# A change to a kernel

A Trainium2 kernel in Tile. Each change is traced through the code before it is run; then its result is given, and at the end why.

## The reference

~~~python
import numpy as np
def setup_inputs():
    batch, n_heads, seq_t, seq_s, channels = 8, 12, 512, 512, 64
    return {
        "x": np.random.randn(batch, n_heads, seq_t, channels).astype(np.float32),
        "y": np.random.randn(batch, n_heads, seq_s, channels).astype(np.float32),
    }
def reference(x: np.ndarray, y: np.ndarray) -> np.ndarray:
    return np.einsum('bhtc,bhsc->bhts', x, y).astype(np.float32)
import numpy as _np_drawn
_drawn = setup_inputs
def setup_inputs():
    _np_drawn.random.seed(105514959)
    return _drawn()
~~~

## The kernel

This version passes the check below.

~~~python
from contextlib import ExitStack
import concourse.bass as bass
import concourse.tile as tile
from concourse import bass_utils, mybir
from concourse._compat import with_exitstack
from concourse.masks import make_identity
@with_exitstack
def kernel_body(
    ctx: ExitStack,
    tc: tile.TileContext,
    x: bass.AP,
    y: bass.AP,
    out: bass.AP,
):
    nc = tc.nc
    B, H, T, C = x.shape
    _, _, S, _ = y.shape
    P = 128
    G = 4
    Q = P // G
    R = T // Q
    NG = B * H // G
    K = R // 2
    fp32 = mybir.dt.float32
    bf16 = mybir.dt.bfloat16
    assert C * 2 == P and S == T and R == 16
    xv = x.rearrange("b h t c -> (b h t c)").rearrange("(g p n) -> g p n", p=P, n=R * C)
    yv = y.rearrange("b h t c -> (b h t c)").rearrange("(g p n) -> g p n", p=P, n=R * C)
    ov = out.rearrange("b h t s -> (b h t s)").rearrange("(g p n) -> g p n", p=P, n=R * S)
    const = ctx.enter_context(tc.tile_pool(name="const", bufs=1))
    lpool = ctx.enter_context(tc.tile_pool(name="lpool", bufs=6))
    bpool = ctx.enter_context(tc.tile_pool(name="bpool", bufs=2))
    tpool = ctx.enter_context(tc.tile_pool(name="tpool", bufs=2))
    opool = ctx.enter_context(tc.tile_pool(name="opool", bufs=4))
    ptpool = ctx.enter_context(tc.tile_pool(name="ptpsum", bufs=2, space=bass.MemoryType.PSUM))
    pmpool = ctx.enter_context(tc.tile_pool(name="pmpsum", bufs=3, space=bass.MemoryType.PSUM))
    loaded = {}
    def load(g):
        xs = lpool.tile([P, R * C], fp32)
        ys = lpool.tile([P, R * C], fp32)
        nc.sync.dma_start(ys, yv[g])
        nc.sync.dma_start(xs, xv[g])
        loaded[g] = (xs, ys)
    for g in range(6):
        load(g)
    ident = const.tile([P, P], bf16)
    make_identity(nc, ident)
    def prepare(g, made):
        xs, ys = loaded.pop(g)
        yb = bpool.tile([P, R, 2, C], bf16)
        nc.gpsimd.tensor_copy(
            yb, ys.rearrange("p (r c) -> p r c", c=C).unsqueeze(2).to_broadcast([P, R, 2, C])
        )
        xb = bpool.tile([P, R * C], bf16)
        nc.gpsimd.tensor_copy(xb, xs)
        if g + 6 < NG:
            load(g + 6)
        yield
        yT = tpool.tile([P, G * Q, R], bf16)
        xT = tpool.tile([P, K, P], bf16)
        for half in range(2):
            pt = ptpool.tile([P, K, P], bf16)
            for k in range(K):
                nc.tensor.transpose(
                    pt[:, k, :], yb[:, half * K + k].rearrange("p a c -> p (a c)"), ident
                )
            dst = yT[:, :, half * K:(half + 1) * K].rearrange("p n k -> p k n")
            if half == 0:
                nc.vector.tensor_copy(dst, pt)
            else:
                nc.scalar.activation(dst, pt, mybir.ActivationFunctionType.Copy)
            yield
        pt = ptpool.tile([P, K, P], bf16)
        for k in range(K):
            nc.tensor.transpose(pt[:, k, :], xb[:, k * P:(k + 1) * P], ident)
        nc.vector.tensor_copy(xT, pt)
        made[g] = (xT, yT.rearrange("p n k -> p (n k)"))
        yield
    made = {}
    for _ in prepare(0, made):
        pass
    for g in range(NG):
        xT, yT = made.pop(g)
        steps = prepare(g + 1, made) if g + 1 < NG else iter(())
        ot = opool.tile([P, R, S], fp32)
        edge = g == 0 or g == NG - 1
        for k in range(K):
            if k % 2 == 0:
                next(steps, None)
            pm = pmpool.tile([P, 2, S], fp32)
            for h in range(G):
                for par in range(2):
                    nc.tensor.matmul(
                        pm[h * Q:(h + 1) * Q, par, :],
                        xT[par * C:(par + 1) * C, k, h * Q:(h + 1) * Q],
                        yT[par * C:(par + 1) * C, h * S:(h + 1) * S],
                        start=True, stop=True,
                    )
            if k % 2 == 0:
                nc.scalar.activation(ot[:, 2 * k:2 * k + 2, :], pm, mybir.ActivationFunctionType.Copy)
            else:
                nc.vector.tensor_copy(ot[:, 2 * k:2 * k + 2, :], pm)
            if edge and k % 2 == 1:
                a, b = (2 * k - 2) * S, (2 * k + 2) * S
                nc.sync.dma_start(ov[g][:, a:b], ot.rearrange("p r s -> p (r s)")[:, a:b])
        if not edge:
            nc.sync.dma_start(ov[g], ot.rearrange("p r s -> p (r s)"))
_INS = ['x', 'y']
_OUTS = [((8, 12, 512, 512), 'float32')]
def kernel(**inputs):
    import numpy as _np
    import concourse.bacc as _bacc
    import concourse.tile as _tile
    from concourse import mybir as _mybir
    from concourse.bass_utils import run_bass_kernel_spmd as _run
    nc = _bacc.Bacc("TRN2", target_bir_lowering=False, num_devices=1)
    arrays, args = {}, []
    for name in _INS:
        a = _np.ascontiguousarray(inputs[name])
        if a.dtype.kind in "iu":
            a = a.astype(_np.int64)
        arrays[f"in_{name}_dram"] = a
        args.append(nc.dram_tensor(f"in_{name}_dram", a.shape, _mybir.dt.from_np(a.dtype), kind="ExternalInput").ap())
    for i, (shape, dtype) in enumerate(_OUTS):
        dt = _mybir.dt.from_np(_np.dtype(dtype))
        args.append(nc.dram_tensor(f"out_{i}_dram", shape, dt, kind="ExternalOutput").ap())
    with _tile.TileContext(nc) as tc:
        kernel_body(tc, *args)
    r = _run(nc, [arrays], core_ids=[0])
    got = tuple(r.results[0][f"out_{i}_dram"] for i in range(len(_OUTS)))
    return got[0]
~~~

## The check

Each version is built for the chip and then run in the instruction-level simulator with its race detector on. The run must end, and the outputs must be finite and agree with the reference within bounds. A version can fail by a data race, a semaphore race, a deadlock, NaN or inf, wrong values, a read of memory that it has not written, or a refusal by the build. The simulator fills memory that was never written with NaN and refuses most reads of bytes that still belong to an earlier tile. Tile gives a tile its slot at its first write; tiles of one tag take their slots in the order in which the code first writes them, while other ready work may be reordered; a deadlock over slots is found when the kernel is built. The race detector takes semaphore waits and drains, with what follows from them, as order. Queue order serves between TensorE's matmuls and transposes, except in the row-tile case below; on another engine it does not order a compute instruction's write after an earlier compute instruction's read, whatever the distance. It also counts as data races, when nothing orders them, two engines on one PSUM bank and 32-partition quadrant, reads included; two matmuls from different row tiles of one tiling mode into one bank and quadrant; and two Pool instructions in which different Q7 cores both read or both write the same 16 partitions, the cores being counted from each operand's start partition. A wait on an engine's compute instruction covers its earlier compute instructions. Most reads of SBUF or PSUM bytes last written under another tensor's name are refused, padding included.

## Change 1, to the kernel above

~~~diff
--- before.py
+++ after.py
@@ -21,90 +21,171 @@
     R = T // Q
     NG = B * H // G
     K = R // 2
+    BODY = 6
+    NL = 6
+    NO = 4
+    NT = 2
     fp32 = mybir.dt.float32
     bf16 = mybir.dt.bfloat16
-    assert C * 2 == P and S == T and R == 16
+    COPY = mybir.ActivationFunctionType.Copy
+    assert C * 2 == P and S == T and R == 16 and NG % BODY == 0
     xv = x.rearrange("b h t c -> (b h t c)").rearrange("(g p n) -> g p n", p=P, n=R * C)
     yv = y.rearrange("b h t c -> (b h t c)").rearrange("(g p n) -> g p n", p=P, n=R * C)
     ov = out.rearrange("b h t s -> (b h t s)").rearrange("(g p n) -> g p n", p=P, n=R * S)
-    const = ctx.enter_context(tc.tile_pool(name="const", bufs=1))
-    lpool = ctx.enter_context(tc.tile_pool(name="lpool", bufs=6))
-    bpool = ctx.enter_context(tc.tile_pool(name="bpool", bufs=2))
-    tpool = ctx.enter_context(tc.tile_pool(name="tpool", bufs=2))
-    opool = ctx.enter_context(tc.tile_pool(name="opool", bufs=4))
-    ptpool = ctx.enter_context(tc.tile_pool(name="ptpsum", bufs=2, space=bass.MemoryType.PSUM))
-    pmpool = ctx.enter_context(tc.tile_pool(name="pmpsum", bufs=3, space=bass.MemoryType.PSUM))
-    loaded = {}
-    def load(g):
-        xs = lpool.tile([P, R * C], fp32)
-        ys = lpool.tile([P, R * C], fp32)
-        nc.sync.dma_start(ys, yv[g])
-        nc.sync.dma_start(xs, xv[g])
-        loaded[g] = (xs, ys)
-    for g in range(6):
-        load(g)
-    ident = const.tile([P, P], bf16)
-    make_identity(nc, ident)
-    def prepare(g, made):
-        xs, ys = loaded.pop(g)
-        yb = bpool.tile([P, R, 2, C], bf16)
-        nc.gpsimd.tensor_copy(
-            yb, ys.rearrange("p (r c) -> p r c", c=C).unsqueeze(2).to_broadcast([P, R, 2, C])
-        )
-        xb = bpool.tile([P, R * C], bf16)
-        nc.gpsimd.tensor_copy(xb, xs)
-        if g + 6 < NG:
-            load(g + 6)
-        yield
-        yT = tpool.tile([P, G * Q, R], bf16)
-        xT = tpool.tile([P, K, P], bf16)
-        for half in range(2):
-            pt = ptpool.tile([P, K, P], bf16)
+    sb = ctx.enter_context(tc.tile_pool(name="sb", bufs=1))
+    ps = ctx.enter_context(tc.tile_pool(name="ps", bufs=1, space=bass.MemoryType.PSUM))
+    ident = sb.tile([P, P], bf16)
+    xs = sb.tile([P, NL, R * C], fp32)
+    ys = sb.tile([P, NL, R * C], fp32)
+    xb = sb.tile([P, NT, R * C], bf16)
+    yb = sb.tile([P, NT, R, 2, C], bf16)
+    xT = sb.tile([P, NT, K, P], bf16)
+    yT = sb.tile([P, NT, G * Q, R], bf16)
+    ot = sb.tile([P, NO, R, S], fp32)
+    pt = ps.tile([P, 2, K, P], bf16)
+    pm = ps.tile([P, 3, 2, S], fp32)
+    sem = {}
+    def S_(name):
+        if name not in sem:
+            sem[name] = tc.alloc_semaphore(name)
+        return sem[name]
+    def store_cuts(g):
+        n = 4 if g in (0, NG - 1) else 1
+        return [(i * R // n, (i + 1) * R // n) for i in range(n)]
+    landed = [0] * NG
+    for g in range(NG):
+        landed[g] = 16 * sum(len(store_cuts(i)) for i in range(g % NO, g + 1, NO))
+    with tc.tile_critical():
+        for name in ("ident", "yb", "xb", "T", "y0", "y1", "x", "ma", "mv", "oa", "ov"):
+            S_(name)
+        for i in range(NL):
+            S_(f"ldx{i}"), S_(f"ldy{i}")
+        for i in range(NO):
+            S_(f"st{i}")
+        for i in range(2):
+            S_(f"pt{i}")
+        for i in range(3):
+            S_(f"pm{i}")
+        def load(g):
+            i = g % NL
+            if g >= NL:
+                nc.sync.wait_ge(S_("y1"), g - NL + 1)
+                nc.sync.wait_ge(S_("x"), g - NL + 1)
+            nc.sync.dma_start(ys[:, i], yv[g]).then_inc(S_(f"ldy{i}"), 16)
+            nc.sync.dma_start(xs[:, i], xv[g]).then_inc(S_(f"ldx{i}"), 16)
+        for g in range(NL):
+            load(g)
+        done = 0
+        for g in range(NG):
+            o = ot[:, g % NO].rearrange("p r s -> p (r s)")
+            for a, b in store_cuts(g):
+                done += 1
+                nc.sync.wait_ge(S_("oa"), done)
+                nc.sync.wait_ge(S_("ov"), done)
+                nc.sync.dma_start(ov[g][:, a * S:b * S], o[:, a * S:b * S]).then_inc(S_(f"st{g % NO}"), 16)
+            if g + NL < NG:
+                load(g + NL)
+        for g in range(NG - NO, NG):
+            nc.sync.wait_ge(S_(f"st{g % NO}"), landed[g])
+        make_identity(nc, ident)
+        nc.gpsimd.drain().then_inc(S_("ident"), 1)
+        for g in range(NG):
+            i, t = g % NL, g % NT
+            nc.gpsimd.wait_ge(S_(f"ldy{i}"), 16 * (g // NL + 1))
+            if g >= NT:
+                nc.gpsimd.wait_ge(S_("y1"), g - NT + 1)
+            nc.gpsimd.tensor_copy(
+                yb[:, t], ys[:, i].rearrange("p (r c) -> p r c", c=C).unsqueeze(2).to_broadcast([P, R, 2, C])
+            ).then_inc(S_("yb"), 1)
+            nc.gpsimd.wait_ge(S_(f"ldx{i}"), 16 * (g // NL + 1))
+            if g >= NT:
+                nc.gpsimd.wait_ge(S_("x"), g - NT + 1)
+            nc.gpsimd.tensor_copy(xb[:, t], xs[:, i]).then_inc(S_("xb"), 1)
+        nc.gpsimd.sem_inc(S_("yb"), 1)
+        nc.gpsimd.sem_inc(S_("xb"), 1)
+        pe = nc.tensor
+        def take(name, n=1):
+            pe.wait_ge(S_(name), n)
+            pe.sem_inc(S_(name), -n)
+        def transposes(src, bank, signal):
+            take(f"pt{bank}")
             for k in range(K):
-                nc.tensor.transpose(
-                    pt[:, k, :], yb[:, half * K + k].rearrange("p a c -> p (a c)"), ident
+                ins = pe.transpose(pt[:, bank, k], src(k), ident)
+            ins.then_inc(S_(signal), 1)
+        def prepare(i):
+            t = i % NT
+            take("yb")
+            for half in range(2):
+                transposes(
+                    lambda k: yb[:, t, half * K + k].rearrange("p a c -> p (a c)"),
+                    (3 * i + half) % 2, f"y{half}",
                 )
-            dst = yT[:, :, half * K:(half + 1) * K].rearrange("p n k -> p k n")
-            if half == 0:
-                nc.vector.tensor_copy(dst, pt)
+                yield
+            take("xb")
+            transposes(lambda k: xb[:, t, k * P:(k + 1) * P], (3 * i + 2) % 2, "x")
+            yield
+        pe.wait_ge(S_("ident"), 1)
+        for i in range(2):
+            pe.sem_inc(S_(f"pt{i}"), 1)
+        for i in range(3):
+            pe.sem_inc(S_(f"pm{i}"), 1)
+        for _ in prepare(0):
+            pass
+        with pe.Fori(0, NG // BODY):
+            for i in range(BODY):
+                t = i % NT
+                steps = prepare(i + 1)
+                take("T", 3)
+                for k in range(K):
+                    if k in (1, 3, 5):
+                        next(steps)
+                    m = (i * K + k) % 3
+                    take(f"pm{m}")
+                    for h in range(G):
+                        for par in range(2):
+                            ins = pe.matmul(
+                                pm[h * Q:(h + 1) * Q, m, par, :],
+                                xT[par * C:(par + 1) * C, t, k, h * Q:(h + 1) * Q],
+                                yT[par * C:(par + 1) * C, t, h * Q:(h + 1) * Q].rearrange("c n k -> c (n k)"),
+                                start=True, stop=True,
+                            )
+                    ins.then_inc(S_("ma" if k % 2 == 0 else "mv"), 1)
+        def copy(eng, dst, src):
+            if eng is nc.scalar:
+                return eng.activation(dst, src, COPY)
+            return eng.tensor_copy(dst, src)
+        def evacuate(eng, g, j):
+            t, bank = g % NT, (3 * g + j) % 2
+            eng.wait_ge(S_(("y0", "y1", "x")[j]), g + 1)
+            if j < 2:
+                dst, src = yT[:, t, :, j * K:(j + 1) * K], pt[:, bank].rearrange("p k n -> p n k")
             else:
-                nc.scalar.activation(dst, pt, mybir.ActivationFunctionType.Copy)
-            yield
-        pt = ptpool.tile([P, K, P], bf16)
-        for k in range(K):
-            nc.tensor.transpose(pt[:, k, :], xb[:, k * P:(k + 1) * P], ident)
-        nc.vector.tensor_copy(xT, pt)
-        made[g] = (xT, yT.rearrange("p n k -> p (n k)"))
-        yield
-    made = {}
-    for _ in prepare(0, made):
-        pass
-    for g in range(NG):
-        xT, yT = made.pop(g)
-        steps = prepare(g + 1, made) if g + 1 < NG else iter(())
-        ot = opool.tile([P, R, S], fp32)
-        edge = g == 0 or g == NG - 1
-        for k in range(K):
-            if k % 2 == 0:
-                next(steps, None)
-            pm = pmpool.tile([P, 2, S], fp32)
-            for h in range(G):
-                for par in range(2):
-                    nc.tensor.matmul(
-                        pm[h * Q:(h + 1) * Q, par, :],
-                        xT[par * C:(par + 1) * C, k, h * Q:(h + 1) * Q],
-                        yT[par * C:(par + 1) * C, h * S:(h + 1) * S],
-                        start=True, stop=True,
-                    )
-            if k % 2 == 0:
-                nc.scalar.activation(ot[:, 2 * k:2 * k + 2, :], pm, mybir.ActivationFunctionType.Copy)
-            else:
-                nc.vector.tensor_copy(ot[:, 2 * k:2 * k + 2, :], pm)
-            if edge and k % 2 == 1:
-                a, b = (2 * k - 2) * S, (2 * k + 2) * S
-                nc.sync.dma_start(ov[g][:, a:b], ot.rearrange("p r s -> p (r s)")[:, a:b])
-        if not edge:
-            nc.sync.dma_start(ov[g], ot.rearrange("p r s -> p (r s)"))
+                dst, src = xT[:, t], pt[:, bank]
+            copy(eng, dst, src).then_inc(S_(f"pt{bank}"), 1)
+        for eng, mine, first, ready, stored in (
+            (nc.vector, (0, 2), 1, "mv", "ov"),
+            (nc.scalar, (1,), 0, "ma", "oa"),
+        ):
+            def prep(g, js):
+                if g < NG:
+                    for j in js:
+                        evacuate(eng, g, j)
+                        eng.drain().then_inc(S_("T"), 1)
+            prep(0, mine)
+            for g in range(NG):
+                o = g % NO
+                if g >= NO:
+                    eng.wait_ge(S_(f"st{o}"), landed[g - NO])
+                after = {2 * (j + (first == 0)): j for j in mine}
+                cuts = [b for _, b in store_cuts(g)]
+                for k in range(first, K, 2):
+                    m = (g * K + k) % 3
+                    eng.wait_ge(S_(ready), g * (K // 2) + k // 2 + 1)
+                    copy(eng, ot[:, o, 2 * k:2 * k + 2], pm[:, m]).then_inc(S_(f"pm{m}"), 1)
+                    if 2 * k + 2 in cuts or 2 * k + 4 in cuts:
+                        eng.drain().then_inc(S_(stored), 1)
+                    if k // 2 < 3 and k // 2 in mine:
+                        prep(g + 1, (k // 2,))
 _INS = ['x', 'y']
 _OUTS = [((8, 12, 512, 512), 'float32')]
 def kernel(**inputs):
~~~

### Trace

1. The diff, hunk by hunk.
- Constants: `BODY = 6`, `NL = 6`, `NO = 4`, `NT = 2`, and the assert `NG % BODY == 0`.
- The rotating pools become fixed tensors: `ident`, `xs`, `ys`, `xb`, `yb`, `xT`, `yT`, `ot` in SBUF and `pt`, `pm` in PSUM.
- Semaphores are made by hand inside `tile_critical`: `ident`, `yb`, `xb`, `T`, `y0`, `y1`, `x`, `ma`, `mv`, `oa`, `ov`, and `ldx*`, `ldy*`, `st*`, `pt*`, `pm*`.
- The sync queue does loads and stores; the Pool queue does casts and two extra `sem_inc`.
- The PE queue becomes a `Fori` of `NG // BODY` trips over a six-group body, consuming tokens with `take`.
- The vector and scalar queues evacuate `pt` and `pm`, unrolled over `NG`.

2. Space. Per partition: `xs` and `ys` 24576 bytes each, `xb` 4096, `yb` 8192, `xT` 4096, `yT` 8192, `ot` 4·16·512·4 = 131072, `ident` 256. The sum is 205056 bytes, about 200.3 KiB, against about 208 KiB. PSUM: `pt` is 2·8·128·2 = 4096 bytes (banks of 2 KiB, one per index), `pm` is 3·2·2048 = 12288, together exactly 16 KiB and eight banks. It fits.

3. Trip counts. NG = 96/4 = 24, so the loop has 4 trips. Static indices must repeat with the body: t has period 2, and 6 is even; the `pt` index 3i+j advances by 18 per trip, even; `pm` advances by 48, divisible by 3. Group g = 6n+i therefore uses the same slot on PE as on the unrolled engines.

4. Loads. `load(g)` for g = 6 waits `y1` ≥ 1 and `x` ≥ 1. Do these cover the Pool casts that read `ys[:, 0]`? The PE transposes of group 0 follow `take("yb")` and `take("xb")`, which follow those casts' increments. The overwrite is ordered.

5. Stores. For g = 0 the cuts are 4, 8, 12, 16. Scalar at k = 0 has 2k+4 = 4 and drains; vector at k = 1 has 2k+2 = 4 and drains. Each engine adds one per cut. For a middle group the cut is 16: scalar at k = 6, vector at k = 7. `done` matches both. Reuse of `ot` slot 0 at g = 4 waits `st0` ≥ 64, which is four stores of 16. No two stores of one slot are left outstanding across its reuse.

6. Matmul placement. `par` 0 and 1 are row tiles at partitions 0 and 64, and they write `pm[.., m, 0]` and `pm[.., m, 1]`, different banks. No row-tile conflict arises. The last matmul carries `ma` or `mv`; the Trainium skill's TensorE page says matmuls complete in program order, so that increment covers all eight.

7. `pm` tokens. Start value 1 for each of the three. Group 0: k = 0, 1, 2 take m = 0, 1, 2; k = 3 takes m = 0 after scalar's copy of k = 0. k = 7 needs m = 1 from scalar's copy of k = 4, which comes after scalar's prep of `y1`, signalled at PE's k = 3. All reachable. Takes total 192; supply is 3 + 192.

8. `T`. `prepare(0)` yields three evacuations and drains, T = 3. The first `take("T", 3)` sets it to 0. Group 1's transposes are issued at k = 1, 3, 5, after that take, so its three increments cannot mix with the former three. The writes to `yT[:, t]` for g+1 wait on transposes that follow the matmuls of g-1 in PE order, so the old reads are covered too.

9. Does the loop body ask for more groups than exist? At i = 5 it runs `prepare(6)`; on trips 0, 1, 2 this is groups 6, 12, 18. On trip 3 it is group 24, which does not exist. For `yb` and `xb`, Pool adds `nc.gpsimd.sem_inc(S_("yb"), 1)` and the same for `xb`: 25 increments for 25 takes. Those two close. The source `yb[:, 0]` holds group 22, written memory.

10. The same question for `pt`. `transposes` begins with `take(f"pt{bank}")`. Supply is one initial `pe.sem_inc` per bank, plus one `.then_inc(S_(f"pt{bank}"), 1)` per `evacuate`. Evacuations are guarded by `if g < NG`, so `prep(24, ...)` does nothing. Indices 3g+j run 0..71 for evacuations: 36 even, 36 odd. Supply is 37 per bank. Takes run over 0..74: 38 even, 37 odd.

11. By hand in the last group, g = 23. All of group 23's evacuations are done before `take("T", 3)`, so `pt0` = 1 and `pt1` = 1.
- k = 1: `take("yb")` passes, `take("pt0")` leaves 0, eight transposes, `y0` reaches 25.
- k = 3: `take("pt1")` leaves 0, `y1` reaches 25.
- k = 5: `take("xb")` passes, then bank (3·6+2) % 2 = 0, so `take("pt0")` waits for ≥ 1 with value 0.

Vector's `prep(24, (0,))` emitted no copy, so no increment of `pt0` remains anywhere. PE stops before matmuls k = 5. Vector then waits on `mv` ≥ 23·4+3 = 95 with value 94; scalar waits for `ma` of k = 6; sync waits for the third `oa`/`ov` cut of group 23. Nothing releases them.

12. Another spot: the trailing Pool `sem_inc` on `xb`. The Trainium skill's PSUM page says a sequencer instruction waits only for dispatch of earlier ones, so this increment may precede the completion of group 23's `xb` copy, and `take("xb")` for group 23 might be met by it. In time, that copy is released by `x` ≥ 22, reached in iteration 20, while PE wants it at k = 5 of iteration 22. This is a possible ambiguity, dependent on how the order is modelled.

13. Weighing. The missing `pt0` token is a count of 38 against 37 and holds on every schedule. The `xb` increment is a possible race, met slightly earlier if reported. The forecast is a hang in the last trip at k = 5, with a semaphore race as the lesser alternative.

Verdict before the run: it deadlocks (chance of passing: 3 in 100).

### Result

The version failed with a data race.

~~~text
RaceCondition: Single-core race (core 0)
READ(ident_61) without proper synchronization with prior op WRITE(ident_61) which is Pool instruction #5, but this READ is only synchronized with Pool instructions through #4.
Prior Instruction I-251 :  PL Memset out=[dt.bfloat16@ident_61_set:[[128, 128], [1, 128]]] mode=Const constant=0 
Current Instruction I-252 :  PL TensorScalarAffineSelect out=[dt.bfloat16@ident_61_set:[[128, 128], [1, 128]]] in=[R[Pool_val_1065353216_253], dt.bfloat16@ident_61_set:[[128, 128], [1, 128]]] base=0 pattern=[[-1, 128]] channel_multiplier=1 compare_op=AluOpType.not_equal fill_value=nan 
~~~

## Trying a fix

Pool instruction #5, the Memset I-251, writes `ident_61`; the current I-252, a TensorScalarAffineSelect, reads it knowing Pool only through #4. Both come from `make_identity(nc, ident)`, which change 1 moved inside `tc.tile_critical()`. Tile adds no wait between them there, and the following drain comes after both. The helper must stand before the section, where Tile orders its steps; the drain stays to signal PE. The same slip, queue position taken for completion, is in Pool's trailing `sem_inc` on `yb` and `xb`, flagged for `xb` in step 12: group 23's take could be met early. Drains cure both. Steps 10 and 11 hold too: `pt0` has 38 takes against 37 tokens. Vector must supply one after `y0` reaches 25, since evacuation 70, whose token take 72 consumes, is scalar's.

~~~diff
--- before.py
+++ after.py
@@ -56,4 +56,5 @@
     for g in range(NG):
         landed[g] = 16 * sum(len(store_cuts(i)) for i in range(g % NO, g + 1, NO))
+    make_identity(nc, ident)
     with tc.tile_critical():
         for name in ("ident", "yb", "xb", "T", "y0", "y1", "x", "ma", "mv", "oa", "ov"):
@@ -88,5 +89,4 @@
         for g in range(NG - NO, NG):
             nc.sync.wait_ge(S_(f"st{g % NO}"), landed[g])
-        make_identity(nc, ident)
         nc.gpsimd.drain().then_inc(S_("ident"), 1)
         for g in range(NG):
@@ -102,6 +102,6 @@
                 nc.gpsimd.wait_ge(S_("x"), g - NT + 1)
             nc.gpsimd.tensor_copy(xb[:, t], xs[:, i]).then_inc(S_("xb"), 1)
-        nc.gpsimd.sem_inc(S_("yb"), 1)
-        nc.gpsimd.sem_inc(S_("xb"), 1)
+        nc.gpsimd.drain().then_inc(S_("yb"), 1)
+        nc.gpsimd.drain().then_inc(S_("xb"), 1)
         pe = nc.tensor
         def take(name, n=1):
@@ -172,4 +172,7 @@
                         evacuate(eng, g, j)
                         eng.drain().then_inc(S_("T"), 1)
+                elif js == (0,):
+                    eng.wait_ge(S_("y0"), NG + 1)
+                    eng.drain().then_inc(S_(f"pt{3 * NG % 2}"), 1)
             prep(0, mine)
             for g in range(NG):
~~~

Tile now orders the memset before the select, and the Pool drain still precedes PE's first use of `ident`. Pool's last tokens follow all its copies. Vector's extra token makes `pt0` 38 against 38, and its wait on `y0` is reached at k = 1, before PE asks at k = 5. No space is added. The remaining risk is how the hand-made section meets Tile's order at its entry, or an unseen race in the loop. Chance of passing: 77 in 100.

The patched version passed the check.

The pass confirms the patch as a whole: it cures the race by real order, though it was not run on a chip. No run tested the Pool drains or the added `pt0` token alone, so the hang and the early take stay counted, not shown. The identity is now made before the hand-ordered section, which gives up its place among that section's work; a completion wait between its two steps inside would also serve.

## Why change 1 failed

The deciding rule is the check's: queue order serves only between TensorE's matmuls and transposes, and not across row tiles of one tiling mode into one bank and quadrant, so on Pool a write and a later read of the same bytes need a wait or a drain between them. In the first kernel the identity was built outside any critical section, where Tile generates the semaphores.

Harm on a chip is unclear. Both operands cover the same 128 partitions from the same start, so each Q7 core reads what it wrote itself; the stale reads in the Trainium skill's GPSIMD reference concern partitions that a different core wrote.

The trace in hindsight. No step visited `make_identity(nc, ident)`. Step 1 even leaves it out of the Pool queue's work, although the call had moved under hand synchronization.

The hang of steps 10 and 11 holds on recount. It lies in the last trip, though, far behind the identity, and no run shows it: the patched version supplies the missing token together with the first repair.

Step 12 named only `xb`; the trailing `yb` increment was as open to dispatch before the last copies complete. The patched version puts both on drains. Step 13 ranked a late fault first.

To carry over. When code moves from Tile's tracking into `tile_critical`, expand each helper call into its instructions and look for a completion wait or a drain between every dependent pair, including two on the same Pool queue; only between TensorE instructions, and not across row tiles of one tiling mode into one bank and quadrant, does queue order serve. A drain after the helper orders only what follows it.
